# A change to a kernel

A Trainium2 kernel in Tile. Each change is traced through the code before it is run; then its result is given, and at the end why.

## The inputs

From the reference program:

~~~python
D_MODEL = 1024
BATCH = 1
SEQ = 1024
DEPTH = 1
PLE_DIM = 256
POOL_GROUPS = 4
POOL_WIDTH = D_MODEL // 2
POOL_GROUP_DIM = POOL_WIDTH // POOL_GROUPS
POOL_WINDOWS = (2, 4, 8, 16)
MAX_WINDOW = 16
LRU_WIDTH = D_MODEL
LRU_HEADS = 8
LRU_HEAD_DIM = LRU_WIDTH // LRU_HEADS
CONV_WIDTH = 4
LRU_C = 8.0
N_BRANCHES = 2
D_FF = ((8 * D_MODEL // 3 + 255) // 256) * 256
RMS_EPS = 1e-6
IN_COLS = POOL_WIDTH + 2 * LRU_WIDTH + N_BRANCHES * D_MODEL
kernel_name = "hybrid_pool_rglru_gated_block"
_drawn_inputs = setup_inputs
def setup_inputs(seed: int = 0) -> dict:
    key = jax.random.key(seed)
    ks = jax.random.split(key, 32)
    f32 = jnp.float32
    nrm = lambda k, shape, fan_in: jax.random.normal(k, shape, f32) * (fan_in ** -0.5)
    gain = lambda k, shape: 1.0 + 0.02 * jax.random.normal(k, shape, f32)
    small = lambda k, shape: 0.02 * jax.random.normal(k, shape, f32)
    u = jax.random.uniform(ks[14], (DEPTH, LRU_WIDTH), f32, 0.9, 0.999)
    s = u ** (1.0 / LRU_C)
    lru_lambda = jnp.log(s) - jnp.log1p(-s)
    return {
        "x": jax.random.normal(ks[0], (BATCH, SEQ, D_MODEL), f32),
        "p": jax.random.normal(ks[1], (DEPTH, BATCH, SEQ, PLE_DIM), f32),
        "norm1_g": gain(ks[2], (DEPTH, D_MODEL)),
        "w_in": nrm(ks[3], (DEPTH, D_MODEL, IN_COLS), D_MODEL),
        "b_gate": small(ks[4], (DEPTH, N_BRANCHES, D_MODEL)),
        "pool_w": nrm(ks[5], (DEPTH, POOL_GROUPS, POOL_GROUP_DIM, POOL_GROUP_DIM), POOL_GROUP_DIM),
        "pool_scale": 1.0 + 0.1 * jax.random.normal(ks[6], (DEPTH, POOL_WIDTH), f32),
        "pool_proj": nrm(ks[7], (DEPTH, POOL_WIDTH, D_MODEL), POOL_WIDTH),
        "conv_w": nrm(ks[8], (DEPTH, CONV_WIDTH, LRU_WIDTH), CONV_WIDTH),
        "conv_b": small(ks[9], (DEPTH, LRU_WIDTH)),
        "w_rg": nrm(ks[10], (DEPTH, LRU_HEADS, LRU_HEAD_DIM, LRU_HEAD_DIM), LRU_HEAD_DIM),
        "b_rg": small(ks[11], (DEPTH, LRU_HEADS, LRU_HEAD_DIM)),
        "w_ig": nrm(ks[12], (DEPTH, LRU_HEADS, LRU_HEAD_DIM, LRU_HEAD_DIM), LRU_HEAD_DIM),
        "b_ig": small(ks[13], (DEPTH, LRU_HEADS, LRU_HEAD_DIM)),
        "lru_lambda": lru_lambda,
        "lru_proj": nrm(ks[15], (DEPTH, LRU_WIDTH, D_MODEL), LRU_WIDTH),
        "w_out": nrm(ks[16], (DEPTH, D_MODEL, D_MODEL), D_MODEL),
        "norm2_g": gain(ks[17], (DEPTH, D_MODEL)),
        "w_ffn_in": nrm(ks[18], (DEPTH, D_MODEL, 2 * D_FF), D_MODEL),
        "w_ffn_out": nrm(ks[19], (DEPTH, D_FF, D_MODEL), D_FF),
        "ple_norm_g": gain(ks[20], (DEPTH, D_MODEL)),
        "w_ple_gate": nrm(ks[21], (DEPTH, D_MODEL, D_MODEL), D_MODEL),
        "w_ple_proj": nrm(ks[22], (DEPTH, PLE_DIM, D_MODEL), PLE_DIM),
        "final_g": gain(ks[23], (D_MODEL,)),
    }
def setup_inputs(seed=0):
    import zlib
    import numpy as np
    out = dict(_drawn_inputs(seed))
    spreads = {}
    factors = {'norm1_g': 5.045,
     'b_gate': 8.0,
     'b_rg': 8.0,
     'b_ig': 8.0,
     'norm2_g': 4.582,
     'ple_norm_g': 8.0,
     'final_g': 2.904}
    for name, (base, spread) in spreads.items():
        noise = np.random.default_rng([zlib.crc32(name.encode()), seed]).standard_normal(out[name].shape)
        drawn = base * np.exp(spread * noise) if base else spread * noise
        out[name] = __import__('jax').numpy.asarray(drawn.astype(out[name].dtype))
    for name, factor in factors.items():
        out[name] = (out[name] * factor).astype(out[name].dtype)
    return out
~~~

## The kernel

This version passes the check below. Parts that the changes do not touch are left out, as marked.

~~~python
from collections import deque
from contextlib import ExitStack
import concourse.bass as bass
import concourse.tile as tile
from concourse import mybir
from concourse._compat import with_exitstack
F32 = mybir.dt.float32
BF16 = mybir.dt.bfloat16
F32R = mybir.dt.float32r
AF = mybir.ActivationFunctionType
ALU = mybir.AluOpType
ET = mybir.EngineType
P = 128
D = 1024
T = 1024
H = 512
KD = D // P
DFF = 2816
NJ = DFF // P
PLE = 256
KP = PLE // P
NG = 4
NH = 8
EPS = 1e-6
LRU_C = 8.0
# ... lines 26 to 34 stand in the diff
PRODUCT = {1: ("A11", "B11", "A"), 2: ("A12", "B21", "B"), 3: ("S4", "B22", "C"),
           4: ("A22", "T4", "A"), 5: ("S1", "T1", "C"), 6: ("S2", "T2", "A"), 7: ("S3", "T3", "A")}
# ... lines 37 to 42 stand in the diff
    nc = tc.nc
    act, dve, pool, pe = nc.scalar, nc.vector, nc.gpsimd, nc.tensor
    cp = ctx.enter_context(tc.tile_pool(name="cp", bufs=1))
    ap_ = ctx.enter_context(tc.tile_pool(name="ap", bufs=1))
    dp = ctx.enter_context(tc.tile_pool(name="dp", bufs=1, space=bass.MemoryType.DRAM))
    pp = ctx.enter_context(tc.tile_pool(name="pp", bufs=8, space=bass.MemoryType.PSUM))
    ctx.enter_context(tc.manual_schedule(engines={ET.PE, ET.SP, ET.DVE, ET.Activation, ET.Pool}))
    def at(name, dt=F32):
        return ap_.tile([P, T], dt, name=name, tag="a", bufs=NA)
    def ps():
        return pp.tile([P, H], F32, name="ps", tag="ps")
    def spill(name):
        return dp.tile([P, T], F32, name=name, tag=name)
    LOW, HIGH = slice(0, H), slice(H, T)
# ... lines 57 to 59 left out
    for _ in range(NWARM):
# ... lines 61 to 71 left out
    def col(base, i):
        return cv[:, base + i:base + i + 1]
    def hi(op, x):
        act.copy(op[:, :x.shape[1]], x)
    def lo(op, x):
        n = x.shape[1]
        dve.tensor_tensor(op[:, H:H + n], x, op[:, :n].bitcast(F32), ALU.subtract)
    def split(x, name):
        ops = at(name, F32R), at(name, F32R)
        for op, s in zip(ops, (LOW, HIGH)):
            hi(op, x[:, s])
        for op, s in zip(ops, (LOW, HIGH)):
            lo(op, x[:, s])
        return ops
    def split_scaled(x, scale, name):
        ops = at(name, F32R), at(name, F32R)
        for op, s in zip(ops, (LOW, HIGH)):
            act.activation(op[:, :H], x[:, s], AF.Copy, scale=scale)
        for op, s in zip(ops, (LOW, HIGH)):
            dve.scalar_tensor_tensor(op[:, H:], x[:, s], scale, op[:, :H].bitcast(F32), ALU.mult,
                                     ALU.subtract)
        return ops
    class Raw:
        def __init__(self, src):
            self.src, self.tile = src, None
        def load(self):
            if self.tile is None:
                n = self.src.shape[-1]
                self.tile = at("wr")
                nc.sync.dma_start(self.tile[:, :n], self.src)
    class Direct:
        def __init__(self, raw, a, b):
            self.raw, self.a, self.b = raw, a, b
        def load(self):
            self.raw.load()
        def first(self):
            self.x = self.raw.tile[:, self.a:self.b]
            self.op = at("w", F32R)
            hi(self.op, self.x)
        def second(self):
            lo(self.op, self.x)
            del self.x
# ... lines 114 to 129 stand in the diff
                dve.tensor_sub(s2, s1, a11)
                return s2
            if "s34" not in self.s:
# ... lines 133 to 142 stand in the diff
        def load(self):
            if self.name in ("A11", "A12"):
                self.pair.r1.load()
            else:
                self.pair.r2.load()
        def first(self):
            self.x = self.pair.sum_of(self.name)
            self.op = at("w", F32R)
            hi(self.op, self.x)
        def second(self):
            lo(self.op, self.x)
            del self.x
    def mm3(bank, wop, c, xop, first, last, more=False):
        a, b = wop[:, c * P:(c + 1) * P], wop[:, H + c * P:H + (c + 1) * P]
        pe.matmul(bank, a, xop[:, :H], start=first, stop=False, skip_group_check=more)
        pe.matmul(bank, a, xop[:, H:], start=False, stop=False, skip_group_check=more)
        pe.matmul(bank, b, xop[:, :H], start=False, stop=last, skip_group_check=more)
    def mm6(banks, wop, c, xops, first, last):
        a, b = wop[:, c * P:(c + 1) * P], wop[:, H + c * P:H + (c + 1) * P]
        for w, s, f, e in ((a, LOW, first, False), (a, HIGH, False, False), (b, LOW, False, last)):
# ... lines 163 to 181 stand in the diff
    units = []
    inserted = deque()
    def drive():
        wseq, place = [], {}
        for u in units:
            for w in u.wops:
                if id(w) not in place:
                    place[id(w)] = len(wseq)
                    wseq.append(w)
        loaded = made = done = 0
        at_w = 0
        before = None
        def after():
# ... lines 195 to 238 stand in the diff
        else:
            sq = at("sq")
            act.activation(sq, x, AF.Square)
            dve.tensor_add(ss, ss, sq)
    class Rstd:
        def __init__(self, ss, t0=0, t1=T):
            self.ss, self.t0, self.t1, self.n = ss, t0, t1, (t1 - t0) // P
        def sums(self, last=None):
            n = self.n
            m = ps()
            for i in range(n):
                t = self.t0 + i * P
                pe.matmul(m[:, i:i + 1], self.ss[:, t:t + P], mean, start=True, stop=last is None)
# ... lines 252 to 263 left out
        def spread(self, r=None, keep=True):
            r = self.r if r is None else r
            rep = at("rstd") if keep else None
            for b in range(0, self.n, 4):
                bank = ps()
                n = min(4, self.n - b)
                for i in range(n):
                    pe.matmul(bank[:, i * P:(i + 1) * P],
                              r[:, b + i:b + i + 1].broadcast_to([P, P]), ident, start=True, stop=True)
                if not keep:
                    return bank
                act.copy(rep[:, self.t0 + b * P:self.t0 + (b + n) * P], bank[:, :n * P])
            return rep
    class Acts:
        def __init__(self):
            self.op = {}
            self.a, self.b, self.t12 = {}, {}, {}
        def put(self, k, name, x):
            op = at("x" + name, F32R)
            hi(op, x)
            self.op[name, k] = op
            return op, x
        def top(self, k, x):
# ... lines 287 to 322 stand in the diff
        def unit(i, q):
            wname, xname, bname = PRODUCT[q]
            w = Sum(ws[i], wname)
            def emit():
                if (i, bname) not in banks:
# ... lines 328 to 335 stand in the diff
                    outs[i] = out_of(i)
                outs[i](q, banks[i, bname])
# ... lines 338 to 347 stand in the diff
    class Plain:
        def __init__(self, then1, then2):
            self.then = then1, then2
            self.z, self.left = None, {2, 3}
        def __call__(self, q, bank):
            if self.z is None:
                self.z = at("z"), at("z")
            self.left.discard(q)
            z1, z2 = self.z
            if q == 1:
                act.copy(z1[:, LOW], bank)
            elif q == 2:
                dve.tensor_add(z1[:, LOW], z1[:, LOW], bank)
            elif q == 6:
                act.copy(z1[:, HIGH], bank)
            elif q == 3:
                dve.tensor_add(z1[:, HIGH], z1[:, HIGH], bank)
            elif q == 5:
                act.copy(z2[:, HIGH], bank)
            elif q == 7:
                dve.tensor_add(z2[:, HIGH], z2[:, HIGH], bank)
            else:
                act.copy(z2[:, LOW], bank)
                self.then[1](z2)
            if q in (2, 3) and not self.left:
# ... lines 373 to 426 stand in the diff
                xa.top(k, xk[k])
            elif name == "B21":
# ... lines 429 to 434 stand in the diff
        lam = cv[:, C_LAM:C_LAM + NH]
# ... lines 436 to 442 stand in the diff
        pool.tensor_scalar(acc, s2, 1.0 / 17, 1.0 / 15, ALU.mult, ALU.add)
        for q in (13, 11, 9, 7, 5, 3, 1):
            pool.tensor_mul(acc, acc, s2)
            pool.tensor_scalar(acc, acc, 1.0 / q, None, ALU.add)
        pool.tensor_mul(acc, acc, s_)
        pool.tensor_scalar(mx, lam, -1.0, 0.0, ALU.mult, ALU.max)
        pool.tensor_add(acc, acc, acc)
        pool.tensor_add(acc, acc, mx)
        pool.tensor_scalar(nsp, acc, -LRU_C, None, ALU.mult)
        pool.tensor_scalar(psp, acc, LRU_C, None, ALU.mult)
        yield 0.4
    gl_spill = [spill(f"gl{c}") for c in range(NH)]
    y_spill = [spill(f"y{c}") for c in range(NH)]
# ... lines 456 to 466 stand in the diff
                                     ALU.mult, ALU.add)
            yield 1.3
        w = at("wrgo", F32R)
        xo = at("xc0", F32R), at("xc1", F32R)
# ... lines 471 to 481 stand in the diff
            def emit():
                banks.extend((ps(), ps()))
                for i in (0, 1):
                    mm3(banks[i], w, i, xo[h], True, True)
            def post():
                s = (LOW, HIGH)[h]
                act.activation(r[:, s], banks[0], AF.Sigmoid, bias=col(C_BR, c))
                act.activation(ig[:, s], banks[1], AF.Sigmoid, bias=col(C_BI, c))
# ... lines 490 to 516 stand in the diff
        yield 2.3
        dve.tensor_mul(ig, ig, gl)
        yield 1.2
        nc.sync.dma_start(y_spill[c], ig)
# ... lines 521 to 526 stand in the diff
        cur = z
        for i in range(gi + 1):
            d = 1 << i
            nxt = at("ws")
            pool.tensor_copy(nxt[:, :d], cur[:, :d])
            dve.tensor_add(nxt[:, d:], cur[:, d:], cur[:, :T - d])
            cur = nxt
            yield 1.3
        dve.tensor_mul(cur[:, :w], cur[:, :w], icnt[:, :w])
        dve.tensor_sub(cur[:, :w], cur[:, :w], z[:, :w])
        dve.scalar_tensor_tensor(cur[:, w:], cur[:, w:], 1.0 / w, z[:, w:], ALU.mult, ALU.subtract)
        yield 1.6
        wo = at("wpo", F32R)
        xo = at("pl0", F32R), at("pl1", F32R)
# ... lines 541 to 547 stand in the diff
        yield 1.6
        banks = []
        mx_ = at("mx")
        def emit():
            banks.extend((ps(), ps()))
            mm6(banks, wo, 0, xo, True, True)
        def post():
            for b, s in zip(banks, (LOW, HIGH)):
                act.activation(mx_[:, s], b, AF.Copy, scale=col(C_PS, gi))
            nc.sync.dma_start(m_spill[gi], mx_)
            have.add(("mx", gi))
        inserted.append(Unit([], emit, post))
        yield 0.5
    ZP, ZL, ZG, ZS = 0, 4, 12, 20
# ... lines 562 to 567 stand in the diff
            act.activation(z, z, AF.Gelu_apprx_tanh)
            nc.sync.dma_start(gl_spill[i - ZG], z)
            have.add(("gl", i - ZG))
        def gate(z):
            act.activation(z, z, AF.Sigmoid, bias=col(C_BG, i - ZS))
            nc.sync.dma_start(g_spill[i - ZS], z)
        return gate if i >= ZS else gelu if i >= ZG else lru if i >= ZL else pool_
    zs = []
    rest = [(ZP, ZP + 1), (ZP + 2, ZP + 3)] + [(ZS + i, ZS + i + 1) for i in range(0, 16, 2)]
    for c in range(0, NH, 2):
        zs += [(ZL + c, ZL + c + 1), (ZG + c, ZG + c + 1)] + rest[:2]
# ... lines 579 to 586 stand in the diff
            banks = {}
            parts = [(a, min(a + 4, nk)) for a in range(0, nk, 4)]
            for a, b in parts:
                w = Direct(raws, a * P, b * P)
                def emit(m=m, w=w, a=a, b=b, banks=banks):
                    if a == 0:
                        banks[m] = ps(), ps()
                    xs = xs_of()
                    for k in range(a, b):
                        mm6(banks[m], w.op, k - a, xs[k], k == 0, k == nk - 1)
                def post(m=m, b=b, banks=banks):
                    if b == nk:
                        done(m, banks[m])
                def before(m=m, a=a):
                    if pre is not None:
                        pre(m, a)
                units.append(Unit([w], emit, post, before, us=1.36 * (b - a)))
    mixed, ys = {}, {}
    t0 = {}
    gate_of = {}
    def load_gate(i):
        gate_of[i] = at("g")
        nc.sync.dma_start(gate_of[i], g_spill[i])
# ... lines 610 to 637 stand in the diff
            load_gate(m + 1)
    def done_pproj(m, banks):
        g = gate_of.pop(m)
        for b, s in zip(banks, (LOW, HIGH)):
            dve.tensor_mul(g[:, s], g[:, s], b)
        t0[m] = g
    plain([w_pproj[m] for m in range(KD)], NG, lambda: mixed, done_pproj, pre_pproj)
# ... lines 645 to 653 stand in the diff
        g = gate_of.pop(8 + m)
        for b, s in zip(banks, (LOW, HIGH)):
            dve.tensor_mul(g[:, s], g[:, s], b)
        dve.tensor_add(g, g, t0.pop(m))
        ms[m] = split(g, "m")
    plain([w_lru[m] for m in range(KD)], KD, lambda: ys, done_lru, pre_lru)
    h_spill = [spill(f"h{m}") for m in range(KD)]
    va = Acts()
    xr = {}
    def load_xr(m):
        xr[m] = at("xr")
        nc.sync.dma_start(xr[m], xT[m])
# ... lines 666 to 689 left out
    plain([w_out[m] for m in range(KD)], KD, lambda: ms, done_out, pre_out)
    f_spill = [spill(f"f{j}") for j in range(NJ)]
    def pre_fin(name):
        if name == "B11":
            if "pre" in state:
                return
            state["pre"] = True
        elif name != "T1":
            va.make(name)
        if name == "B21":
            state["norm2"].sums()
            n2 = state["norm2"]
            ratio = cp.tile([P, 8], F32, name="ratio")
            dve.reciprocal(ratio, norm1.r)
            dve.tensor_mul(ratio, ratio, n2.r)
            state["ratio"] = ratio
        if name == "T2":
# ... lines 707 to 713 stand in the diff
            g, u = self.g, self.u
            if q == 1:
                act.copy(g[:, LOW], bank)
            elif q == 2:
                dve.tensor_add(g[:, LOW], g[:, LOW], bank)
            elif q == 6:
                act.copy(g[:, HIGH], bank)
            elif q == 3:
                dve.tensor_add(g[:, HIGH], g[:, HIGH], bank)
            elif q == 5:
                act.copy(u[:, HIGH], bank)
            elif q == 7:
# ... lines 726 to 778 stand in the diff
        nc.sync.dma_start(es[m], e_spill[m])
    def ple_gate(m, s, bank, ss, last=False):
        hm = hs[m][:, s]
        g = state["gp"] = at("pg")
        g = g[:, :H]
        dve.tensor_mul(g, bank, state["rstd3"][:, s])
# ... lines 785 to 788 left out
        if m == 0:
            act.activation(ss[:, s], hm, AF.Square)
# ... lines 791 to 823 left out
    plain([w_pg[m] for m in range(KD - NHOLD)], KD, lambda: v2, done_pg, pre_pg)
# ... lines 825 to 829 left out
    for p, s in enumerate((LOW, HIGH)):
        for m in range(KD - NHOLD, KD):
            bank = []
            def emit(p=p, m=m, bank=bank):
                bank.append(ps())
                for k in range(KD):
                    if p == 1 and m == KD - NHOLD and k == 5:
                        halves[0] = Rstd(state["ss4"], 0, H)
                        halves[0].sums()
                    mm3(bank[0], tails[m][k // 4].op, k % 4, v2[k][p], k == 0, k == KD - 1)
                if p == 1 and m == KD - NHOLD:
                    rep = halves[0].spread(keep=False)
                    todo.extend((rep, i, LOW) for i in range(KD))
            def post(p=p, m=m, s=s, bank=bank):
                end = p == 1 and m == KD - 1
                sq = ple_gate(m, s, bank[0], state["ss4"], end)
                if not end:
                    some()
                    return
                while todo:
                    some()
                n4 = Rstd(state["ss4"], H, T)
                n4.sums(sq)
                rep = n4.spread(keep=False)
                for i in range(KD):
                    store(rep, i, HIGH)
            def pre(p=p, m=m):
# ... lines 857 to 860 left out
def kernel(**inputs):
# ... lines 862 to 865 left out
    def cols(v):
        return v.reshape(-1, P).T
    def tiles(w):
        k, m = w.shape
        return np.ascontiguousarray(
            w.reshape(k // P, P, m // P, P).transpose(2, 1, 0, 3)).reshape(m // P, P, k)
    vec = np.concatenate([
        cols(a["norm1_g"][0]), cols(a["b_gate"][0].reshape(-1)), cols(a["pool_scale"][0]),
# ... lines 874 to 879 stand in the diff
        "vec": vec,
        "w_in": tiles(a["w_in"][0]),
        "w_rgig": np.concatenate([a["w_rg"][0], a["w_ig"][0]], axis=2),
        "w_pool": a["pool_w"][0].transpose(1, 0, 2).reshape(P, NG * P),
        "w_pproj": tiles(a["pool_proj"][0]),
# ... lines 885 to 891 stand in the diff
    arrays = {k: np.ascontiguousarray(v) for k, v in arrays.items()}
    nc = bacc.Bacc("TRN2", target_bir_lowering=False, num_devices=1)
    args = [nc.dram_tensor(k, v.shape, F32, kind="ExternalInput").ap() for k, v in arrays.items()]
    args.append(nc.dram_tensor("outT", (KD, P, T), F32, kind="ExternalOutput").ap())
# ... lines 896 to 899 left out
    return np.ascontiguousarray(got.reshape(D, T).T).reshape(1, T, D)
~~~

## The check

Each version is built for the chip and then run in the instruction-level simulator with its race detector on. The run must end, and the outputs must be finite and agree with the reference within bounds. A version can fail by a data race, a semaphore race, a deadlock, NaN or inf, wrong values, a read of memory that it has not written, or a refusal by the build. The simulator fills memory that was never written with NaN and refuses most reads of bytes that still belong to an earlier tile. Tile gives a tile its slot at its first write; tiles of one tag take their slots in the order in which the code first writes them, while other ready work may be reordered; a deadlock over slots is found when the kernel is built.

## Change 1, to the kernel above

~~~diff
--- before.py
+++ after.py
@@ -26,9 +26,10 @@
 NA = 51
 NWARM = 10
 NHOLD = 4
-CHUNKS = ((0, 8), (8, 16), (16, 22))
+CHUNKS = ((0, 4), (4, 8), (8, 11))
 AHEAD = 2
-LOADS = 5
+LOADS = 4
+RATE = 0.5
 C_G1, C_BG, C_PS, C_CW, C_CB, C_BR, C_BI, C_LAM, C_G2, C_G3, C_GF = (
     0, 8, 24, 28, 60, 68, 76, 84, 92, 100, 108)
 NCONST = 116
@@ -37,6 +38,7 @@
 class Unit:
     def __init__(self, wops, emit, post=None, pre=None, us=2.7):
         self.wops, self.emit, self.post, self.pre, self.us = wops, emit, post, pre, us
+        self.ahead, self.loads = AHEAD, LOADS
 @with_exitstack
 def hybrid_block(ctx: ExitStack, tc: tile.TileContext, xT, pT, vec, w_in, w_rgig, w_pool,
                  w_pproj, w_lru, w_out, w_fin, w_fout, w_pg, w_pp, outT):
@@ -114,16 +116,19 @@
     class PairOf:
         def __init__(self, src1, src2):
             self.r1, self.r2, self.s = Raw(src1), Raw(src2), {}
+            self.n = src1.shape[-1] // 2
         def sum_of(self, name):
-            a11, a12 = self.r1.tile[:, LOW], self.r1.tile[:, HIGH]
-            a21, a22 = self.r2.tile[:, LOW], self.r2.tile[:, HIGH]
+            n = self.n
+            low, high = slice(0, n), slice(H, H + n)
+            a11, a12 = self.r1.tile[:, :n], self.r1.tile[:, n:2 * n]
+            a21, a22 = self.r2.tile[:, :n], self.r2.tile[:, n:2 * n]
             if name[0] == "A":
                 return {"A11": a11, "A12": a12, "A21": a21, "A22": a22}[name]
             if name in ("S1", "S2"):
                 if "s12" not in self.s:
                     self.s["s12"] = at("s12")
                 t = self.s["s12"]
-                s1, s2 = t[:, LOW], t[:, HIGH]
+                s1, s2 = t[:, low], t[:, high]
                 if name == "S1":
                     dve.tensor_add(s1, a21, a22)
                     return s1
@@ -133,10 +138,10 @@
                 self.s["s34"] = at("s34")
             t = self.s["s34"]
             if name == "S3":
-                dve.tensor_sub(t[:, LOW], a11, a21)
-                return t[:, LOW]
-            dve.tensor_sub(t[:, HIGH], a12, self.s["s12"][:, HIGH])
-            return t[:, HIGH]
+                dve.tensor_sub(t[:, low], a11, a21)
+                return t[:, low]
+            dve.tensor_sub(t[:, high], a12, self.s["s12"][:, high])
+            return t[:, high]
     class Sum:
         def __init__(self, pair, name):
             self.pair, self.name = pair, name
@@ -163,19 +168,37 @@
             for bank, xop in zip(banks, xops):
                 pe.matmul(bank, w, xop[:, s], start=f, stop=e)
     background = deque()
+    have = set()
     credit = [0.0]
+    def step(g):
+        try:
+            return next(g)
+        except StopIteration:
+            background.remove(g)
+            return 0.0
     def run_background(us):
-        credit[0] = min(credit[0] + us, 4.0)
-        while background and credit[0] > 0:
-            g = background[0]
-            try:
-                cost = next(g)
-            except StopIteration:
-                background.popleft()
-                continue
-            credit[0] -= cost
-            if len(background) > 1:
-                background[0], background[1] = background[1], background[0]
+        credit[0] = min(credit[0] + us, 3.0)
+        waiting = []
+        while credit[0] > 0:
+            g = next((g for g in list(background)[:2] if g not in waiting), None)
+            if g is None:
+                return
+            cost = step(g)
+            if cost is None:
+                waiting.append(g)
+            else:
+                credit[0] -= cost
+                if g in background and len(background) > 1 and background[0] is g:
+                    background[0], background[1] = background[1], background[0]
+    def force(*keys):
+        while any(k not in have for k in keys):
+            assert background or inserted, keys
+            for g in list(background)[:2]:
+                step(g)
+            while inserted:
+                u = inserted.popleft()
+                u.emit()
+                u.post()
     def finish(g):
         for _ in g:
             pass
@@ -195,44 +218,32 @@
             if before is not None and before.post is not None:
                 before.post()
         for u in units:
-            while True:
-                extra = inserted.popleft() if inserted else None
-                if extra is None:
-                    break
+            while inserted:
                 after()
-                before = extra
-                extra.emit()
-                run_background(0.5)
+                before = inserted.popleft()
+                before.emit()
             after()
             before = u
             for w in u.wops:
                 at_w = max(at_w, place[id(w)])
-            ahead = getattr(u, "ahead", AHEAD)
-            while loaded < len(wseq) and loaded <= at_w + ahead + 1 + LOADS:
+            last = min(at_w + u.ahead, len(wseq) - 1)
+            while loaded < len(wseq) and loaded <= last + 1 + u.loads:
                 wseq[loaded].load()
                 loaded += 1
-            while done < len(wseq) and done <= at_w + ahead:
-                if made <= done:
-                    wseq[made].first()
-                    made += 1
+            while done < made and done <= last:
                 wseq[done].second()
                 done += 1
-                if made < len(wseq) and made <= at_w + ahead + 1:
-                    wseq[made].first()
-                    made += 1
+            while made < len(wseq) and made <= last + 1:
+                wseq[made].first()
+                made += 1
+            while done <= at_w:
+                wseq[done].second()
+                done += 1
             if u.pre is not None:
                 u.pre()
-            run_background(u.us * 0.42)
+            run_background(u.us * RATE)
             u.emit()
         after()
-    def need(key):
-        while key not in have:
-            g = background[0]
-            try:
-                next(g)
-            except StopIteration:
-                background.popleft()
-    have = set()
     def add_square(x, ss, first):
         if first:
             act.activation(ss, x, AF.Square)
@@ -287,36 +298,38 @@
             self.a[k] = x
         def bottom(self, k, x):
             self.b[k] = x
+        def source(self, k, name):
+            a, b = self.a.get(k), self.b.get(k)
+            if name == "B11":
+                return a[:, LOW]
+            if name == "B21":
+                return b[:, LOW]
+            if name == "B22":
+                return b[:, HIGH]
+            if name == "T1":
+                self.t12[k] = at("t12")
+                x = self.t12[k][:, LOW]
+                dve.tensor_sub(x, a[:, HIGH], a[:, LOW])
+            elif name == "T2":
+                x = self.t12[k][:, HIGH]
+                dve.tensor_sub(x, b[:, HIGH], self.t12[k][:, LOW])
+            elif name == "T3":
+                x = a[:, HIGH]
+                dve.tensor_sub(x, b[:, HIGH], x)
+            else:
+                x = b[:, LOW]
+                dve.tensor_sub(x, x, self.t12[k][:, HIGH])
+            return x
         def make(self, name):
             before = None
             for k in range(4):
-                a, b = self.a.get(k), self.b.get(k)
-                if name == "B11":
-                    x = a[:, LOW]
-                elif name == "T1":
-                    self.t12[k] = at("t12")
-                    x = self.t12[k][:, LOW]
-                    dve.tensor_sub(x, a[:, HIGH], a[:, LOW])
-                elif name == "B21":
-                    x = b[:, LOW]
-                elif name == "T2":
-                    x = self.t12[k][:, HIGH]
-                    dve.tensor_sub(x, b[:, HIGH], self.t12[k][:, LOW])
-                elif name == "B22":
-                    x = b[:, HIGH]
-                elif name == "T3":
-                    x = a[:, HIGH]
-                    dve.tensor_sub(x, b[:, HIGH], x)
-                else:
-                    x = b[:, LOW]
-                    dve.tensor_sub(x, x, self.t12[k][:, HIGH])
-                now = self.put(k, name, x)
+                now = self.put(k, name, self.source(k, name))
                 if before is not None:
                     lo(*before)
                 before = now
             lo(*before)
     ORDER = ("B11", "T1", "B21", "T2", "B22", "T3", "T4")
-    def strassen(acts, pairs, out_of, pre=None):
+    def strassen(acts, pairs, out_of, pre=None, nk=4, last=None):
         ws = [PairOf(*p) for p in pairs]
         banks = {}
         outs = {}
@@ -328,8 +341,8 @@
                     banks[i, bname] = ps()
                 bank = banks[i, bname]
                 first = q in (1, 2, 5)
-                for k in range(4):
-                    mm3(bank, w.op, k, acts.op[xname, k], first and k == 0, k == 3,
+                for k in range(nk):
+                    mm3(bank, w.op, k, acts.op[xname, k], first and k == 0, k == nk - 1,
                         not first)
             def post():
                 if i not in outs:
@@ -338,10 +351,13 @@
             u = Unit([w], emit, post)
             if pre is not None and i == 0:
                 u.pre = lambda: pre(xname)
+            elif last is not None and i == len(pairs) - 1:
+                u.pre = lambda: last(q)
             return u
         n = len(pairs)
-        seq = [(i, q) for q in (1, 5, 2, 6, 3, 7) for i in (0, 1)] + [(2, 1), (0, 4), (1, 4)]
-        for i in range(2, n - 1):
+        seq = [(i, q) for q in (1, 5, 2, 6, 3, 7) for i in range(3)] + [(3, 1)]
+        seq += [(i, 4) for i in range(3)]
+        for i in range(3, n - 1):
             seq += [(i, 5), (i, 2), (i, 6), (i, 3), (i, 7), (i + 1, 1), (i, 4)]
         seq += [(n - 1, q) for q in (5, 6, 3, 7, 2, 4)]
         units.extend(unit(i, q) for i, q in seq)
@@ -373,54 +389,49 @@
                 self.then[0](z1)
     ps_raw = [at("pr") for _ in range(KP)]
     xk = [at("x") for _ in range(KD)]
-    nc.sync.dma_start(ps_raw[0], pT[0])
-    wpp = [Raw(w_pp[m]) for m in range(KD)]
-    wpp_ops = [Direct(r, 0, PLE) for r in wpp]
-    wpp[0].load()
-    nc.sync.dma_start(ps_raw[1], pT[1])
+    wpp_ops = [Direct(Raw(w_pp[m]), 0, PLE) for m in range(KD)]
+    for k in range(KP):
+        nc.sync.dma_start(ps_raw[k], pT[k])
+        wpp_ops[k].load()
     act.dma_start(cv, vec)
-    wpp[1].load()
-    for k in range(2):
+    for k in range(KD):
         nc.sync.dma_start(xk[k], xT[k])
-    wpp[2].load()
-    wpp[3].load()
+        if KP + k < KD:
+            wpp_ops[KP + k].load()
     e_spill = [spill(f"e{m}") for m in range(KD)]
     pops = [split(r, "p") for r in ps_raw]
     ss1 = at("ss")
     norm1 = Rstd(ss1)
-    def load_x(k):
-        nc.sync.dma_start(xk[k], xT[k])
+    state = {}
     def ple_unit(m):
         banks = []
         w = wpp_ops[m]
         def emit():
             banks.extend((ps(), ps()))
-            if m == KD - 1:
+            if m == 5:
                 norm1.sums()
             for k in range(KP):
                 mm6(banks, w.op, k, pops[k], k == 0, k == KP - 1)
+            if m == 6:
+                state["rstd1"] = norm1.spread()
         def post():
             e = at("e")
             act.copy(e[:, LOW], banks[0])
             dve.tensor_copy(e[:, HIGH], banks[1])
             nc.sync.dma_start(e_spill[m], e)
         def pre():
-            if m < 3:
-                load_x(2 + 2 * m)
-                load_x(3 + 2 * m)
-            add_square(xk[m], ss1, m == 0)
+            if m < KD // 2:
+                for k in (2 * m, 2 * m + 1):
+                    add_square(xk[k], ss1, k == 0)
         u = Unit([w], emit, post, pre)
-        u.ahead = 3 if m < 3 else 9
+        u.ahead = 2 if m < 4 else 2 * m - 5
         return u
     for m in range(KD):
         units.append(ple_unit(m))
     xa = Acts()
-    state = {}
     def normed(x, g):
         dve.scalar_tensor_tensor(x, x, g, state["rstd1"], ALU.mult, ALU.mult)
     def pre_z(name):
-        if "rstd1" not in state:
-            state["rstd1"] = norm1.spread()
         for k in range(4):
             if name == "B11":
                 normed(xk[k], col(C_G1, k))
@@ -429,6 +440,8 @@
                 normed(xk[4 + k], col(C_G1, 4 + k))
                 xa.bottom(k, xk[4 + k])
         xa.make(name)
+        if name == "T4":
+            have.add("xa")
     sc = cp.tile([P, 8, NH], F32, name="sc")
     e_, d_, s_, s2, acc, mx, nsp, psp = (sc[:, i, :] for i in range(8))
     def softplus():
@@ -436,7 +449,7 @@
         act.activation(e_, lam, AF.Abs)
         act.activation(e_, e_, AF.Exp, scale=-1.0)
         pool.tensor_scalar(d_, e_, 2.0, None, ALU.add)
-        yield 0.4
+        yield None
         dve.reciprocal(d_, d_)
         pool.tensor_mul(s_, e_, d_)
         pool.tensor_mul(s2, s_, s_)
@@ -456,11 +469,13 @@
     g_spill = [spill(f"g{i}") for i in range(16)]
     m_spill = [spill(f"mx{i}") for i in range(NG)]
     def chain(c, z):
+        while "xa" not in have:
+            yield None
         wr = at("wrg")
         nc.sync.dma_start(wr[:, :2 * P], w_rgig[c])
         xc = at("xc")
         act.activation(xc, z, AF.Identity, scale=col(C_CW, 3 * NH + c), bias=col(C_CB, c))
-        yield 1.2
+        yield None
         for j in (2, 1, 0):
             d = 3 - j
             dve.scalar_tensor_tensor(xc[:, d:], z[:, :T - d], col(C_CW, j * NH + c), xc[:, d:],
@@ -471,11 +486,12 @@
         hi(w, wr[:, :2 * P])
         hi(xo[0], xc[:, LOW])
         hi(xo[1], xc[:, HIGH])
-        yield 0.8
+        yield None
         lo(w, wr[:, :2 * P])
         lo(xo[0], xc[:, LOW])
+        yield 1.1
         lo(xo[1], xc[:, HIGH])
-        yield 1.6
+        yield 0.7
         r, ig = at("r"), at("ig")
         def half(h):
             banks = []
@@ -490,27 +506,27 @@
                 have.add(("rg", c, h))
             return Unit([], emit, post)
         inserted.append(half(0))
-        yield 0.3
+        yield None
         inserted.append(half(1))
         while ("rg", c, 1) not in have:
-            yield 0.7
+            yield None
         th, q = at("th"), at("q")
         act.activation(th, r, AF.Tanh, scale=psp[:, c:c + 1])
         act.activation(r, r, AF.Exp, scale=nsp[:, c:c + 1])
-        yield 1.2
         act.activation(q, r, AF.Square)
         dve.tensor_mul(ig, ig, xc)
         yield 1.2
+        yield None
         dve.scalar_tensor_tensor(th, q, 1.0, th, ALU.add, ALU.mult)
         dve.tensor_scalar(th, th, 0.0, None, ALU.max)
         yield 1.9
         act.activation(th, th, AF.Sqrt)
         pool.memset(th[:, 0:1], 1.0)
+        while ("gl", c) not in have:
+            yield None
         gl = at("gl")
-        while ("gl", c) not in have:
-            yield 0.5
         nc.sync.dma_start(gl, gl_spill[c])
-        yield 1.2
+        yield None
         dve.tensor_mul(ig, ig, th)
         yield 1.2
         dve.tensor_tensor_scan(ig, r, ig, 0.0, ALU.mult, ALU.add)
@@ -521,6 +537,8 @@
         have.add(("y", c))
     wpo = {}
     def pooling(gi, z):
+        while "xa" not in have:
+            yield None
         w = 2 << gi
         wr = at("wrp")
         nc.sync.dma_start(wr[:, :P], w_pool[:, gi * P:(gi + 1) * P])
@@ -541,7 +559,7 @@
         hi(wo, wr[:, :P])
         hi(xo[0], cur[:, LOW])
         hi(xo[1], cur[:, HIGH])
-        yield 0.8
+        yield None
         lo(wo, wr[:, :P])
         lo(xo[0], cur[:, LOW])
         lo(xo[1], cur[:, HIGH])
@@ -562,6 +580,8 @@
     def then(i):
         def lru(z):
             background.append(chain(i - ZL, z))
+            if i == ZL + NH - 1:
+                background.append(begin_mixed())
         def pool_(z):
             background.append(pooling(i, z))
         def gelu(z):
@@ -579,8 +599,11 @@
         rest = rest[2:]
     zs += rest
     background.append(softplus())
+    def last_z(q):
+        if q == 6:
+            have.add("free")
     strassen(xa, [(w_in[a], w_in[b]) for a, b in zs],
-             lambda i: Plain(then(zs[i][0]), then(zs[i][1])), pre_z)
+             lambda i: Plain(then(zs[i][0]), then(zs[i][1])), pre_z, last=last_z)
     def plain(srcs, nk, xs_of, done, pre=None, cols=0):
         for m, src in enumerate(srcs):
             raws = Raw(src)
@@ -610,28 +633,25 @@
     def reload(src, into, key, name):
         x = at(name)
         nc.sync.dma_start(x, src)
-        yield 0.2
-        into[key] = split(x, name)
+        yield None
+        yield None
+        ops = into[key] = at(name, F32R), at(name, F32R)
+        hi(ops[0], x[:, LOW])
+        hi(ops[1], x[:, HIGH])
+        yield None
+        lo(ops[0], x[:, LOW])
+        lo(ops[1], x[:, HIGH])
+        have.add((name, "op", key))
         yield 1.4
-    def start_mixed():
-        while background:
-            run_background(1e9)
-        for u in inserted:
-            pass
+    def begin_mixed():
+        while "free" not in have or any(("mx", g) not in have for g in range(NG)):
+            yield None
+        for gi in range(NG):
+            background.append(reload(m_spill[gi], mixed, gi, "mx"))
+        load_gate(0)
     def pre_pproj(m, a):
         if m == 0:
-            while any(("y", c) not in have for c in range(NH)) or any(
-                    ("mx", g) not in have for g in range(NG)):
-                if background:
-                    credit[0] = 0
-                    run_background(3.0)
-                while inserted:
-                    e = inserted.popleft()
-                    e.emit()
-                    e.post()
-            for gi in range(NG):
-                finish(reload(m_spill[gi], mixed, gi, "mx"))
-            load_gate(0)
+            force(*[("y", c) for c in range(NH)], *[("mx", "op", g) for g in range(NG)])
             for c in range(NH):
                 background.append(reload(y_spill[c], ys, c, "y"))
         if m + 1 < KD:
@@ -645,9 +665,10 @@
     ms = {}
     def pre_lru(m, a):
         if m == 0 and a == 0:
-            while background:
-                run_background(1e9)
+            force(*[("y", "op", c) for c in range(4)])
             load_gate(8)
+        if m == 0 and a == 4:
+            force(*[("y", "op", c) for c in range(4, NH)])
         if a == 0 and m + 1 < KD:
             load_gate(8 + m + 1)
     def done_lru(m, banks):
@@ -707,7 +728,7 @@
             state["rep2"] = state["norm2"].spread(state["ratio"])
     class Gated:
         def __init__(self, j):
-            self.j, self.g, self.u = j, None, None
+            self.j, self.g, self.u, self.left = j, None, None, 7
         def __call__(self, q, bank):
             if self.g is None:
                 self.g, self.u = at("fg"), at("fu")
@@ -726,53 +747,101 @@
                 dve.tensor_add(u[:, HIGH], u[:, HIGH], bank)
             else:
                 dve.tensor_mul(u[:, LOW], bank, state["rep2"][:, LOW])
-            self.seen = getattr(self, "seen", 0) + 1
-            if self.seen == 7:
-                rep = state["rep2"]
-                dve.tensor_mul(g, g, rep)
-                act.activation(g, g, AF.Silu)
-                dve.tensor_mul(u[:, HIGH], u[:, HIGH], rep[:, HIGH])
+            self.left -= 1
+            if not self.left:
                 background.append(self.last())
         def last(self):
-            yield 0.1
-            dve.tensor_mul(self.u, self.u, self.g)
+            rep, g, u = state["rep2"], self.g, self.u
+            dve.tensor_mul(g, g, rep)
+            act.activation(g, g, AF.Silu)
+            dve.tensor_mul(u[:, HIGH], u[:, HIGH], rep[:, HIGH])
+            yield 1.9
+            yield None
+            dve.tensor_mul(u, u, g)
+            f_tile[self.j] = u
             yield 1.2
-            nc.sync.dma_start(f_spill[self.j], self.u)
-            have.add(("f", self.j))
-    strassen(va, [(w_fin[j], w_fin[NJ + j]) for j in range(NJ)], Gated, pre_fin)
-    hs, fs = {}, {}
-    v2 = {}
+            if self.j % 2:
+                background.append(hidden_ops(self.j // 2))
+    f_tile = {}
+    f_spill = {(n, k): dp.tile([P, T], F32, name=f"f{n}_{k}", tag=f"f{n}_{k}")
+               for n in ORDER for k in range(NJ // 2)}
+    def hidden_ops(k):
+        while ("T4", 0) not in va.op:
+            yield None
+        acts = Acts()
+        acts.top(k, f_tile.pop(2 * k))
+        acts.bottom(k, f_tile.pop(2 * k + 1))
+        for name in ORDER:
+            x = acts.source(k, name)
+            yield 0.7
+            op, _ = acts.put(k, name, x)
+            yield None
+            lo(op, x)
+            nc.sync.dma_start(f_spill[name, k], op.bitcast(F32))
+            yield 0.7
+        have.add(("f", k))
+    hs, v2 = {}, {}
+    class Loaded:
+        def __init__(self, k0, n):
+            self.k0, self.n, self.op = k0, n, {}
+        def make(self, name):
+            for k in range(self.n):
+                self.op[name, k] = at("f" + name, F32R)
+                nc.sync.dma_start(self.op[name, k].bitcast(F32), f_spill[name, self.k0 + k])
+    class Residual:
+        def __init__(self, c, i):
+            self.c, self.i, self.left = c, i, [4, 3]
+        def __call__(self, q, bank):
+            h = hs[2 * self.i], hs[2 * self.i + 1]
+            for t, s in {1: ((0, LOW),), 2: ((0, LOW),), 6: ((0, HIGH),), 3: ((0, HIGH),),
+                         5: ((1, HIGH),), 7: ((1, HIGH),), 4: ((1, LOW),)}[q]:
+                dve.tensor_add(h[t][:, s], h[t][:, s], bank)
+                self.left[t] -= 1
+                if not self.left[t] and self.c == len(CHUNKS) - 1:
+                    done_fout(2 * self.i + t)
+    def done_fout(m):
+        if "ss3" not in state:
+            state["ss3"] = at("ss")
+            first = True
+        else:
+            first = False
+        v2[m] = split_scaled(hs[m], col(C_G3, m), "v2")
+        add_square(hs[m], state["ss3"], first)
+    def load_h(i):
+        for m in (2 * i, 2 * i + 1):
+            hs[m] = at("h")
+            nc.sync.dma_start(hs[m], h_spill[m])
+    chunks = [Loaded(k0, k1 - k0) for k0, k1 in CHUNKS]
+    def next_chunk(c):
+        def last(q):
+            if c == len(CHUNKS):
+                return
+            if q == 6:
+                force(*[("f", k) for k in range(CHUNKS[c][1])])
+            for name in {6: ("B11", "T1"), 3: ("B21",), 7: ("T2",), 2: ("B22",), 4: ("T3",)}.get(q, ()):
+                chunks[c].make(name)
+            if c == 0 and q == 2:
+                load_h(0)
+            if c == 0 and q == 4:
+                load_h(1)
+        return last
+    strassen(va, [(w_fin[j], w_fin[NJ + j]) for j in range(NJ)], Gated, pre_fin,
+             last=next_chunk(0))
+    for c, (k0, k1) in enumerate(CHUNKS):
+        def pre_fout(name, c=c):
+            if name == "B11" and c == 0:
+                load_h(2)
+            if name == "T1":
+                chunks[c].make("T4")
+            if name == "T2" and c == 0:
+                load_h(3)
+        strassen(chunks[c], [(w_fout[2 * i, :, k0 * 2 * P:k1 * 2 * P],
+                              w_fout[2 * i + 1, :, k0 * 2 * P:k1 * 2 * P]) for i in range(KD // 2)],
+                 lambda i, c=c: Residual(c, i), pre_fout, k1 - k0, next_chunk(c + 1))
     def run_all():
         while background:
-            run_background(1e9)
-    def pre_fout(c, m, a):
-        j0, j1 = CHUNKS[c]
-        if m == 0 and a == 0:
-            run_all()
-            if c == 0:
-                for j in range(j0, j1):
-                    finish(reload(f_spill[j], fs, j, "f"))
-            if c + 1 < len(CHUNKS):
-                for j in range(*CHUNKS[c + 1]):
-                    background.append(reload(f_spill[j], fs, j, "f"))
-        if c == 0 and a == 0:
-            for i in ((0, 1) if m == 0 else (m + 1,)):
-                if i < KD:
-                    hs[i] = at("h")
-                    nc.sync.dma_start(hs[i], h_spill[i])
-    def done_fout(c, m, banks):
-        for b, s in zip(banks, (LOW, HIGH)):
-            dve.tensor_add(hs[m][:, s], hs[m][:, s], b)
-        if c == len(CHUNKS) - 1:
-            if m == 0:
-                state["ss3"] = at("ss")
-            v2[m] = split_scaled(hs[m], col(C_G3, m), "v2")
-            add_square(hs[m], state["ss3"], m == 0)
-    for c, (j0, j1) in enumerate(CHUNKS):
-        plain([w_fout[m, :, j0 * P:j1 * P] for m in range(KD)], j1 - j0,
-              lambda j0=j0, j1=j1: [fs[j] for j in range(j0, j1)],
-              lambda m, banks, c=c: done_fout(c, m, banks),
-              lambda m, a, c=c: pre_fout(c, m, a))
+            for g in list(background)[:2]:
+                step(g)
     es = {}
     def load_e(m):
         es[m] = at("e")
@@ -874,6 +943,7 @@
         cols(a["conv_w"][0].reshape(-1)), cols(a["conv_b"][0]), cols(a["b_rg"][0].reshape(-1)),
         cols(a["b_ig"][0].reshape(-1)), cols(a["lru_lambda"][0]), cols(a["norm2_g"][0]),
         cols(a["ple_norm_g"][0]), cols(a["final_g"])], axis=1)
+    blocks = [2 * k + i for k0, k1 in CHUNKS for i in (0, 1) for k in range(k0, k1)]
     arrays = {
         "xT": a["x"][0].T.reshape(KD, P, T),
         "pT": a["p"][0, 0].T.reshape(KP, P, T),
@@ -885,7 +955,7 @@
         "w_lru": tiles(a["lru_proj"][0]),
         "w_out": tiles(a["w_out"][0]),
         "w_fin": tiles(a["w_ffn_in"][0]),
-        "w_fout": tiles(a["w_ffn_out"][0]),
+        "w_fout": tiles(a["w_ffn_out"][0].reshape(NJ, P, D)[blocks].reshape(DFF, D)),
         "w_pg": tiles(a["w_ple_gate"][0]),
         "w_pp": tiles(a["w_ple_proj"][0]),
     }
~~~

### Trace

1. The hunks, in order.
 - Constants: `CHUNKS` now counts block pairs, `LOADS` 5 to 4, `RATE` 0.5; `NA = 51` stays.
 - `Unit` gains `ahead`, `loads`.
 - `PairOf` takes width `n` (512 or 384).
 - `run_background`, `step`, `force`: two-lane scheduling over `background`, `inserted`.
 - `drive`: order of `load`, `second`, `first`.
 - `Acts.source` split from `make`.
 - `strassen`: `nk`, `last`, and three outputs interleaved at the start instead of two (tag "a", PSUM tag "ps").
 - Prologue and `ple_unit`: load order, `rstd1` moved to m == 6.
 - `chain`, `pooling`, `begin_mixed`, `reload`: yields and keys "xa", "free", "gl", "op".
 - `Gated`, `hidden_ops`, `f_spill` keyed (name, k), `Loaded`, `Residual`, `next_chunk`: the FFN output becomes Strassen.
 - Host: rows of `w_fout` permuted by `blocks`.

2. Host permutation. For chunk (0, 4), `blocks` gives 0,2,4,6 then 1,3,5,7; the slice `k0 * 2 * P:k1 * 2 * P` is 1024 columns, n = 512, so `[:, :n]` holds even blocks and `[:, n:2 * n]` odd ones. `hidden_ops` sets `top` from tile 2k and `bottom` from 2k+1. Chunk (8, 11) gives 768 columns, n = 384, `hi` fills `op[:, :384]`, `lo` fills `op[:, 512:896]`, and `mm3` reads c = 0..2 of each. `Residual` counts four arrivals for tile 0 (1, 2, 6, 3) and three for tile 1 (5, 7, 4). Values agree.

3. PSUM. Do three outputs with banks A, B, C need nine slots out of eight? Order 1, 5, 2: A×3, C×3, then B(0), B(1), B(2). B is used by product 2 only; `after()` issues the post of (0,2) before (2,2) is emitted, so B(0) is free for the ninth allocation. Before (0,6) all B posts are issued, so `spread` finds two banks beside A×3 and C×3. This closes on PRODUCT and on `after()`. Inserted gate units wait for "xa", set at (0,4), when the C banks of the first three outputs are done.

4. Background waits. Can `force` spin? It steps the first two generators and drains `inserted`. At `pre_pproj`, all ("gl", c) are set, "free" was set by `last_z`, and poolings stand ahead of `begin_mixed`; it then appends the four reloads. The keys ("mx", "op", g) and ("y", "op", c) are the ones `reload` adds. For ("f", k), `hidden_ops` waits only for T4 in `va.op`, made at (0,4). No spin.

5. `Loaded` rotation. On the last output the order is 1, 5, 6, 3, 7, 2, 4. At 6, B11 and T1 of the old chunk are dead and 8 new tiles replace them; at 3, T2 replaced by B21; at 7, B22 by T2; at 2, T3 by B22; at 4, B21 by T3; T4 at the next chunk's T1. The sum stays at 28 tiles of chunks of four. `f_spill` writes precede the loads through `force`.

6. Tag "a" has 51 slots for everything from `at`. All five engines are in `manual_schedule`. How many tiles are live at once in the new three-wide opening? Indices: products 1, 5, 2, 6, 3, 7 occupy 0-2, 3-5, 6-8, 9-11, 12-14, 15-17; 18 is (3,1), 19-21 are (0..2, 4).
 Take unit 12, (0,3), where pre makes B22. `last` = 14; loads run to index 19, so r1 of pair 3 is loaded (index 18); `second` runs through 14; `first` through 15.

7. Count for the `w_in` Strassen at that point, while the fourth B22 operand is written:
 - B11, T1, B21, T2, B22: 20.
 - a tiles, still needed by T3: 4; b tiles, needed by T4: 4; t12, whose HIGH half T4 reads: 4.
 - weight operands 12, 13, 14, 15: 4.
 - s34 of pairs 0, 1, 2: S4 of all was computed, S3 of pair 0 still needs its `lo`, S3 of pairs 1 and 2 is yet to be written: 3. s12 is dead after S4.
 - raws: r2 of pairs 0-2 for A22: 3; r1 of pairs 1 and 2 for A11 in S3: 2; r1 of pair 3: 1; total 6.
 - z1, z2 of three outputs: 6.
 Sum 20 + 12 + 4 + 3 + 6 + 6 = 51. `rstd1` was last read by `normed` at B21. This fits with nothing over.

8. The same point in the `w_fin` Strassen. `Gated` holds `fg` and `fu` for three outputs, 6 tiles, in place of z. The va tiles play the same part: `pre_fin` calls `va.make("B22")`, and T3 and T4 still read a, b and t12. One more tile is live: `state["rep2"] = state["norm2"].spread(state["ratio"])`, made at T2 (index 9) with `rep = at("rstd")`, and read by every `Gated` from then on. The sum is 52 against 51. B11 and T1 of va are made in lines left out, but T2 and T4 in `source` read `t12`, and T3 reads a, so those tiles must exist.

9. Could something be freed first? The blocked write is ACT's `hi` of B22 for k = 3. DVE next has `lo` of k = 2 and then of k = 3, which waits on it; neither frees one of the tiles counted, because b and B22 are needed later. PE reaches unit 12 and stops at k = 3, whose operand is that tile, so operand 12 is not released. SP's next raw needs a slot behind this one. r1 of pair 1 is freed by `first(16)`, which comes at unit 13. No release lies ahead of the blocked write in program order.

10. Check on the two-wide opening: B22 falls on index 8, with 32 operands and sources, 4 weight operands, 2 s34, r2 of pairs 0 and 1 plus both raws of pair 2 (4), 4 outputs, rep2: 47. The third output adds 2 outputs, 1 s34 and 2 raws, giving 52, in agreement with step 8. Cutting `LOADS` to 4 does not remove the r1 load of pair 3, reached already at unit 11.

11. Other points of the opening: T3 (index 15) in `w_fin` holds 24 operands, at most two of a after the second `lo`, 4 b, 4 t12, 4 weights, 5 raws, 6 outputs, rep2: 50. T2 gives about 49. Only B22 exceeds the tag.

12. Weighing. Data flow, banks and keys close. The slot count at B22 of the `w_fin` Strassen is one over, independent of timing, since all engines keep code order; the build would find the cycle. The uncertainty is in the left-out lines that fill `va`, where a tile could be shared. The forecast is a deadlock over the slots of tag "a".

Verdict before the run: it deadlocks (chance of passing: 27 in 100).

### Result

The version deadlocked.

~~~text
DeadlockException: Deadlock detected!
Tile xB22_5390 (needed by I-5391, InstTensorCopy from kernel.py::77) is waiting for a slot of tag 'a' of pool 'ap' (bufs=51); all of that tag's slots are held by fg_5111, fg_5132, fg_5153, fu_5112, fu_5133, fu_5154, rstd_5314, s34_5294, s34_5341, s34_5361, t12_4803, t12_4807, t12_4812, t12_4817, w_5296, w_5343, w_5363, w_5380, wr_4890, wr_4923, wr_4959, wr_4992, wr_5028, wr_5358, xB11_4791, xB11_4793, xB11_4796, xB11_4799, xB21_5211, xB21_5213, xB21_5216, xB21_5219, xB22_5382, xB22_5384, xB22_5387, xT1_4805, xT1_4809, xT1_4814, xT1_4819, xT2_5299, xT2_5302, xT2_5306, xT2_5310, xr_4526, xr_4528 [cut]
If the tiles on a line above must be live at the same time, raise bufs= for their tag or give some of them another tag.
  line 966, in kernel: with tile.TileContext(nc) as tc:
~~~

## Trying a fix

Steps 7 to 9 found it: the message blocks the fourth `xB22`, 5390, with six `wr` held, the last, `wr_5358`, likely pair 3's early load. Its list is cut after two `xr`. The repair tried here is to hold that raw back through unit 12, yet it must have both raws of pair 3 by unit 15, for `sum_of`.

~~~diff
--- before.py
+++ after.py
@@ -350,4 +350,6 @@
                 outs[i](q, banks[i, bname])
             u = Unit([w], emit, post)
+            if i < 3 and q in (6, 3):
+                u.loads = 2
             if pre is not None and i == 0:
                 u.pre = lambda: pre(xname)
~~~

Units 9 to 14 load two places less far. Unit 12 stops at index 17, so B22 needs 51 tiles of 51; index 18 comes at unit 13, once operand 12 is released. Unit 15 again loads through 22, before `first` of index 18 reads both raws of pair 3. T3 stays at 50. The risk is a later place: in the first `w_fout` chunk, `hidden_ops` of the last pair also brings the count to about 51. Chance of passing: 64 in 100.

The patched version passed the check.

The run confirms that B22 fits once pair 3's first raw is held back through unit 12, and that unit 15 still finds both its raws. The risk named for the first `w_fout` chunk did not stop the build; no run gives the count there. The patched version was not run on a chip. It cures the fault for the check, keeps the three-wide opening, and gives up two places of load lookahead in units 9 to 14 of each `strassen` call.

## Why change 1 failed

The rule is the check's text: tiles of one tag are first written in code order, so no later tile of the tag can pass a blocked one, and a release that itself waits for the blocked write cannot serve it. Here r1 of pair 1 is such a release: it goes free through the DVE subtraction in `first` of index 16, at unit 13. With DVE kept in code order under `manual_schedule`, that subtraction stands behind the `lo` of the fourth xB22 of unit 12, and this `lo` waits for the blocked `hi`.

The kernel before the change had the same spread at T2. Two interleaved outputs kept its B22 at 46 tiles, so the `rep2` tile fitted with room to spare.

On a chip. The build stops while the instructions are being ordered, so no program exists and nothing reaches a chip.

The trace in hindsight. Steps 7 and 8 decided it: 51 in the `w_in` Strassen, 52 in `w_fin` because of `rep2`. Step 9's claim that no release lies ahead holds.

One loose number stands in step 11: "T2 gives about 49". The recount is 16 operands, 12 sources, 4 weights, 3 of s12 and s34, 6 raws, 6 outputs and rep2, hence 48. It alters nothing.

Step 10 counts one s34 too many for the two-wide opening. At unit 8 `second` has run through index 10, which is S3 of pair 0, so only the s34 of pair 1 is live and the total is 46, not 47. The third output then adds two s34 tiles, not one, so the 52 stands.

The doubt about left-out lines filling `va` is likely settled: the 43 listed tiles other than xr leave room for eight. The patched version, one tile lower at B22, fits the count.

To carry over. When a schedule is widened from two interleaved outputs to three on a shared tag, count the tag's live tiles at every operand-making step in each call of the routine, adding tiles that only one caller keeps, such as `rep2`, and loads that run ahead.
